# A change to a kernel

A Trainium2 kernel in raw Bass. Each change is traced through the code before it is run; then its result is given, and at the end why.

## The inputs

From the reference program:

~~~python
D_MODEL = 2048
BATCH = 1
SEQ = 256
DEPTH = 2
D_MIX = D_MODEL
ATT_GROUPS = ((128, 1), (512, 4), (2048, 16))
N_ATT_GROUPS = len(ATT_GROUPS)
ATT_WIDTH = D_MIX // 4
ATT_HEAD_DIM = 64
ATT_HEADS = ATT_WIDTH // ATT_HEAD_DIM
ATT_QKV = N_ATT_GROUPS * ATT_WIDTH
ROT_DIM = ATT_HEAD_DIM // 4
ROPE_THETA = 500000.0
ATT_BLOCK = 128
SGU_WIDTH = D_MIX // 4
SGU_GROUPS = 4
SGU_GROUP_DIM = SGU_WIDTH // SGU_GROUPS
SGU_CHUNK = 128
MLSTM_WIDTH = D_MIX - ATT_WIDTH - SGU_WIDTH
MLSTM_HEADS = 4
MLSTM_HEAD_DIM = MLSTM_WIDTH // MLSTM_HEADS
MLSTM_CHUNK = 128
CONV_WIDTH = 4
LN_EPS = 1e-5
SPLIT_SIZES = (
    ATT_QKV, ATT_QKV, ATT_QKV, ATT_WIDTH,
    SGU_WIDTH, SGU_WIDTH, SGU_WIDTH,
    MLSTM_WIDTH, MLSTM_WIDTH, MLSTM_WIDTH,
    MLSTM_WIDTH, MLSTM_WIDTH,
    MLSTM_HEADS, MLSTM_HEADS,
)
D_IN = sum(SPLIT_SIZES)
kernel_name = 'hybrid_dilated_attn_sgu_mlstm_deepnorm'
F32 = jnp.float32
_drawn_inputs = setup_inputs
def setup_inputs(seed: int = 0) -> dict:
    key = jax.random.key(seed)
    ks = jax.random.split(key, 16)
    beta = (8.0 * DEPTH) ** -0.25
    x = jax.random.normal(ks[0], (BATCH, SEQ, D_MODEL), F32)
    positions = jnp.broadcast_to(jnp.arange(SEQ, dtype=jnp.int32)[None, :], (BATCH, SEQ))
    w_in = jax.random.normal(ks[1], (DEPTH, D_MODEL, D_IN), F32) * D_MODEL ** -0.5
    sgu_ln_g = 1.0 + 0.1 * jax.random.normal(ks[2], (DEPTH, SGU_WIDTH), F32)
    sgu_ln_b = 0.1 * jax.random.normal(ks[3], (DEPTH, SGU_WIDTH), F32)
    w_spatial = jax.random.normal(ks[4], (DEPTH, SGU_GROUPS, SGU_CHUNK, SGU_CHUNK), F32) * SGU_CHUNK ** -0.5
    b_spatial = 1.0 + 0.1 * jax.random.normal(ks[5], (DEPTH, SGU_GROUPS, SGU_CHUNK), F32)
    conv_w = jax.random.normal(ks[6], (DEPTH, CONV_WIDTH, 2 * MLSTM_WIDTH), F32) * CONV_WIDTH ** -0.5
    conv_b = 0.01 * jax.random.normal(ks[7], (DEPTH, 2 * MLSTM_WIDTH), F32)
    b_igate = 0.1 * jax.random.normal(ks[8], (DEPTH, MLSTM_HEADS), F32)
    b_fgate = jnp.linspace(3.0, 6.0, MLSTM_HEADS, dtype=F32)[None, :] + 0.1 * jax.random.normal(ks[9], (DEPTH, MLSTM_HEADS), F32)
    head_norm_g = 1.0 + 0.1 * jax.random.normal(ks[10], (DEPTH, MLSTM_WIDTH), F32)
    w_out = jax.random.normal(ks[11], (DEPTH, D_MIX, D_MODEL), F32) * (D_MIX ** -0.5) * beta
    ln_g = 1.0 + 0.1 * jax.random.normal(ks[12], (DEPTH, D_MODEL), F32)
    ln_b = 0.1 * jax.random.normal(ks[13], (DEPTH, D_MODEL), F32)
    return {'x': x, 'positions': positions, 'w_in': w_in, 'sgu_ln_g': sgu_ln_g, 'sgu_ln_b': sgu_ln_b,
            'w_spatial': w_spatial, 'b_spatial': b_spatial, 'conv_w': conv_w, 'conv_b': conv_b,
            'b_igate': b_igate, 'b_fgate': b_fgate, 'head_norm_g': head_norm_g, 'w_out': w_out,
            'ln_g': ln_g, 'ln_b': ln_b}
def setup_inputs(seed=0):
    import zlib
    import numpy as np
    out = dict(_drawn_inputs(seed))
    spreads = {}
    factors = {'sgu_ln_g': 7.908,
     'sgu_ln_b': 8.0,
     'b_spatial': 5.623,
     'conv_b': 8.0,
     'b_igate': 64.0,
     'head_norm_g': 2.72}
    for name, (base, spread) in spreads.items():
        noise = np.random.default_rng([zlib.crc32(name.encode()), seed]).standard_normal(out[name].shape)
        drawn = base * np.exp(spread * noise) if base else spread * noise
        out[name] = __import__('jax').numpy.asarray(drawn.astype(out[name].dtype))
    for name, factor in factors.items():
        out[name] = (out[name] * factor).astype(out[name].dtype)
    return out
~~~

## The kernel

This version passes the check below. Parts that the changes do not touch are left out, as marked.

~~~python
from contextlib import ExitStack
import concourse.bass as bass
from concourse import mybir
F32, F32R, I32 = mybir.dt.float32, mybir.dt.float32r, mybir.dt.int32
ALU, ACT, AX = mybir.AluOpType, mybir.ActivationFunctionType, mybir.AxisListType
P = 128
DEPTH, SEQ, D = 2, 256, 2048
TT = SEQ // P
KT = D // P
BW = 512
KC = 2
CH = KT // KC
RING = 4
GROUPS, HEADS, HD = 3, 8, 64
# ... lines 15 to 19 left out
MH, MD = 4, 256
SG, SGD = 4, 128
NG = 2 * MH
# ... lines 23 to 30 left out
N_LOOP = 1
N_SU, N_SV, N_CONV, N_MV, N_MG1, N_SG, N_OUT = 13, 14, 15, 19, 21, 22, 23
NBLK = 27
Q_GATES, Q_SU, Q_SV, Q_CONV, Q_MV, Q_MG1, Q_SG, Q_OUT = 13, 14, 15, 16, 20, 22, 23, 24
# ... lines 35 to 41 stand in the diff
    def __call__(self, ins):
        self.n += 1
# ... lines 44 to 50 stand in the diff
        def sem(name):
            return ctx.enter_context(nc.semaphore(name))
        w_raw = sb("w_raw", [P, RING, KC, BW])
        w_hi = sb("w_hi", [P, RING, KC, BW], F32R)
        w_lo = sb("w_lo", [P, RING, KC, BW], F32R)
        xT_hi = sb("xT_hi", [P, KT, SEQ], F32R)
        xT_lo = sb("xT_lo", [P, KT, SEQ], F32R)
        xres = sb("xres", [P, TT, D])
# ... lines 59 to 64 stand in the diff
        vA = arena[:, 2048:3072].rearrange("p (t c) -> p t c", t=TT)
        pr = arena[:, 3072:4608].rearrange("p (b h s) -> p b h s", b=2, h=2)
        pT = arena[:, 4608:5376].rearrange("p (h s) -> p h s", h=2)
        og = arena[:, 5376:6400].rearrange("p (t c) -> p t c", t=TT)
        oacc = arena[:, 6400:7424].rearrange("p (t c) -> p t c", t=TT)
# ... lines 70 to 76 stand in the diff
        mask = arena[:, 7424:7808]
        dist, dist_and = decay[:, 0, :].bitcast(I32), decay[:, 1, :].bitcast(I32)
        ident = sb("ident", [P, P])
# ... lines 80 to 86 stand in the diff
        pos_f = sb("pos_f", [P, TT])
        freq = sb("freq", [P, ROT])
# ... lines 89 to 125 left out
        gcol = sb("gcol", [P, 2, TT, MH])
        den = sb("den", [P, 3, TT, MH])
# ... lines 128 to 134 stand in the diff
        w_used = sem("w_used")
        tile1_ps = sem("tile1_ps")
        gates_ps = sem("gates_ps")
        z_act, z_dve = sem("z_act"), sem("z_dve")
        xt_ps, xt_hi, xt_lo = sem("xt_ps"), sem("xt_hi"), sem("xt_lo")
# ... lines 140 to 146 stand in the diff
        mask_set, roped = sem("mask_set"), sem("roped")
        qk_ps, qkT_act, qkT_dve = sem("qk_ps"), sem("qkT_act"), sem("qkT_dve")
        scored, masked, probs = sem("scored"), sem("masked"), sem("probs")
        pT_ps, pT_act, pT_dve = sem("pT_ps"), sem("pT_act"), sem("pT_dve")
        pv_done, og_act, og_dve = sem("pv_done"), sem("og_act"), sem("og_dve")
        mdiff_done, factor_done, merged = sem("mdiff_done"), sem("factor_done"), sem("merged")
        rinv_done = sem("rinv_done")
        wsp_ps, wsp_copied, wsp_done = sem("wsp_ps"), sem("wsp_copied"), sem("wsp_done")
        g_act, g_dve, g_ps, col_ps = sem("g_act"), sem("g_dve"), sem("g_ps"), sem("col_ps")
        decay_dve, decay_act, decay_done = sem("decay_dve"), sem("decay_act"), sem("decay_done")
        gelu_done, sv_stats, sv_root, sv_norm, sv_done = (
            sem("gelu_done"), sem("sv_stats"), sem("sv_root"), sem("sv_norm"), sem("sv_done"))
        sgu_ps, sgu_done = sem("sgu_ps"), sem("sgu_done")
        conv_ps, conv_bias, conv_done, conv_silu = (
            sem("conv_ps"), sem("conv_bias"), sem("conv_done"), sem("conv_silu"))
        ag_silu, mg_silu, mo_sigmoid = sem("ag_silu"), sem("mg_silu"), sem("mo_sigmoid")
        msc_ps, msc_done = sem("msc_ps"), sem("msc_done")
# ... lines 164 to 179 stand in the diff
        def carry_pool():
            at = next(spots)
            nc.gpsimd.tensor_tensor(carried[0:1, at:at + 1], sel[0:1, 0, 0:1], sel[0:1, 0, 0:1], ALU.mult)
        last_out = D // BW - 1
        block = ctx.enter_context(nc.Block())
        @block.sync
        def _(sp):
            for l in range(DEPTH):
# ... lines 188 to 200 left out
                sp.wait_ge(gw_lo_done, l + 1)
                sp.dma_start(gw_raw[:], w_in[l, :, GATES:GATES + NG]
                             .rearrange("(k p) n -> p k n", p=P)).then_inc(gw_landed, 16)
# ... lines 204 to 206 left out
                for n, col in ((N_SU, SU), (N_SV, SV), (N_CONV, MQ), (N_CONV + 1, MQ + 1),
                               (N_CONV + 2, MK), (N_CONV + 3, MK + 1), (N_MV, MV), (N_MV + 1, MV + 1),
                               (N_MG1, MG + 1), (N_SG, SGATE)):
# ... lines 210 to 229 stand in the diff
                            pe.wait_ge(z_act, taken_act(l, q - 2))
                    for c in range(c0, c1):
# ... lines 232 to 270 stand in the diff
                if l == 0:
                    pe.sem_inc(xt_ps, CH)
                    for c in range(CH):
                        if c == 0:
                            first_chunk()
                        else:
# ... lines 277 to 286 stand in the diff
                    qk = l * (GROUPS * 2) + g * 2
                    def head_transposes(which):
# ... lines 289 to 292 left out
                        for m in range(PAIRS):
                            for t in range(TT):
                                at = ((m % 2) * TT + t) * P
                                tr = pe.transpose(ps[4 + 2 * which + m // 2][:, at:at + P],
                                                  z[:, which, t, m * P:(m + 1) * P], ident[:])
                        tr.then_inc(qk_ps, 1)
                    def scores(p):
# ... lines 300 to 304 left out
                        for h in range(2):
# ... lines 306 to 308 left out
                            mm = pe.matmul(ps[4 + h][:, P:3 * P], qT[rows, p, P:2 * P], kT[rows, p, :],
                                           start=True, stop=True)
                        mm.then_inc(scored, 1)
                    def prob_transposes(p):
# ... lines 313 to 315 left out
                        for h in range(2):
                            for i in range(3):
                                tr = pe.transpose(ps[6 + h][:, i * P:(i + 1) * P],
# ... lines 319 to 444 left out
                for h in range(MH):
                    pe.matmul(ps[4][:, h:h + 1], scE[:, h, 0:P], ones[:], start=True, stop=True)
                    pe.matmul(ps[4][:, MH + h:MH + h + 1], scE[:, h, P:2 * P], ones[:], start=True, stop=False)
                    mm = pe.matmul(ps[4][:, MH + h:MH + h + 1], scE[:, h, 2 * P:3 * P], ones[:],
                                   start=False, stop=True)
                mm.then_inc(mden_ps, 1)
                for h in range(MH):
# ... lines 452 to 461 left out
                    mm = pe.matmul(o[:, MD:2 * MD], scE[:, h, 2 * P:3 * P], vM[:, 1, v],
                                   start=False, stop=True)
                    mm.then_inc(mnum_ps, 1)
# ... lines 465 to 469 left out
                first_block(N_OUT, Q_OUT, mix, CH, OUT_ORDER, 2, {
                    2: ((h_done, (l + 1) * MH), (mix_ml, l + 1)),
                    6: ((z_dve, taken_dve(l, Q_SG)),)})
# ... lines 473 to 481 stand in the diff
            A = nc.scalar.activation
            act.dma_start(pos_i[:], positions[0].rearrange("(t p) -> p t", p=P),
# ... lines 484 to 499 stand in the diff
                    for c in range(CH):
                        k = slice(c * KC, (c + 1) * KC)
                        act.wait_ge(xt_landed[c], 16)
                        A(xT_hi[:, k, :], xt_raw[:, k, :], ACT.Copy).then_inc(xt_hi, 1)
                        split(0, c, c + 1)
                    for i in range(XP):
                        c = slice(i * BW, (i + 1) * BW)
# ... lines 507 to 513 stand in the diff
                if l == 0:
                    act.wait_ge(tables, 1)
                    A(sincos[:], ang[:], ACT.Sin).then_inc(tables, 1)
                for g in range(GROUPS):
# ... lines 518 to 520 left out
                    def take(n, s, dst):
                        act.wait_ge(w_used, used(l, n, -1))
                        A(dst, ps[2 * s][:], ACT.Copy).then_inc(z_act, 1)
# ... lines 524 to 527 left out
                    def exponentials(p):
                        act.wait_ge(masked, pair + p + 1)
                        for h in range(2):
                            for t, cols in ((0, slice(0, P)), (1, slice(P, 3 * P))):
                                e = A(pr[:, p % 2, h, cols], pr[:, p % 2, h, cols], ACT.Exp, scale=SCALE,
                                      bias=nmax[:, t, 2 * p + h:2 * p + h + 1],
                                      accum_out=ssum[:, t, 2 * p + h:2 * p + h + 1])
                        e.then_inc(probs, 1)
                    def prob_copy(p):
                        act.wait_ge(pT_ps, pair + p + 1)
                        A(pT[:, 0, :], ps[6][:, 0:3 * P], ACT.Copy).then_inc(pT_act, 1)
                    def output_copy(p):
# ... lines 540 to 545 stand in the diff
                    take(n0 + 1, 1, z[:, 0, 0, :])
                    split(n0 + 1, 4, 8)
# ... lines 548 to 607 left out
                for i in range(4):
# ... lines 609 to 613 left out
                    for hf in range(2):
                        for t in range(2):
                            m = 4 * i + 2 * hf + t
                            y = A(conv_y[:, hf, t, :], ps[4 + hf][:, t * SEQ:(t + 1) * SEQ], ACT.Identity,
                                  bias=cb[:, m:m + 1], scale=cw[:, m, 3:4])
# ... lines 619 to 640 left out
                act.wait_ge(w_used, used(l, N_SG, -1))
                A(mix[:, 0, 3 * BW:4 * BW], ps[0][:], ACT.Silu).then_inc(z_act, 1)
                act.wait_ge(z_dve, taken_dve(l, Q_MG1))
                A(mix[:, 1, 3 * BW:4 * BW], mix[:, 1, 3 * BW:4 * BW], ACT.Silu).then_inc(mg_silu, 1)
# ... lines 645 to 648 left out
                act.wait_ge(w_used, used(l, N_OUT, -1))
                A(mix[:, 0, BW:2 * BW], ps[2][:], ACT.Silu)
                A(mix[:, 1, BW:2 * BW], ps[3][:], ACT.Silu).then_inc(z_act, 1)
# ... lines 652 to 666 stand in the diff
            V = nc.vector
            TS, TTn, STT = V.tensor_scalar, V.tensor_tensor, V.scalar_tensor_tensor
            V.memset(eps[:], EPS)
# ... lines 670 to 672 left out
            V.memset(gw[:].bitcast(F32), 0.0)
            dve.sem_inc(w_lo_done, RING)
            dve.sem_inc(z_dve, 2)
# ... lines 676 to 691 stand in the diff
                def take(n, s, dst):
                    dve.wait_ge(w_used, used(l, n, -1))
                    V.tensor_copy(dst, ps[2 * s + 1][:]).then_inc(z_dve, 1)
                if l == 0:
                    for c in range(CH):
                        k = slice(c * KC, (c + 1) * KC)
                        dve.wait_ge(xt_hi, c + 1)
                        TTn(xT_lo[:, k, :], xt_raw[:, k, :], xT_hi[:, k, :].bitcast(F32), ALU.subtract
# ... lines 700 to 706 stand in the diff
                if l == 0:
                    for r in range(ROT):
                        f = V.memset(freq[:, r:r + 1], float(ROPE_THETA ** (-r / ROT)))
# ... lines 710 to 729 left out
                for g in range(GROUPS):
# ... lines 731 to 737 left out
                    def score_maxima(p):
# ... lines 739 to 751 left out
                        TS(nmax[:, :, 2 * p:2 * p + 2], smax[:, :, 2 * p:2 * p + 2], -SCALE, None,
                           ALU.mult).then_inc(masked, 1)
                    def prob_copy(p):
                        dve.wait_ge(pT_ps, pair + p + 1)
                        V.tensor_copy(pT[:, 1, :], ps[7][:, 0:3 * P]).then_inc(pT_dve, 1)
                    def output_copy(p):
# ... lines 758 to 768 stand in the diff
                    split(n0 + 2, 4, 8)
# ... lines 770 to 925 left out
                TTn(mix[:, :, BW:2 * BW], mix[:, :, BW:2 * BW], su[:], ALU.mult).then_inc(z_dve, 1)
                operand(N_OUT, RING, CH, OUT_ORDER, 4, CH)
                def residual(i, t):
                    if l == 0 and t == (1 if i == last_out else 0):
                        dve.wait_ge(x_landed[i], 16)
                    c = xres[:, t, i * BW:(i + 1) * BW]
                    return STT(c, c, ALPHA, ps[2 * (i % 2) + t][:], ALU.mult, ALU.add)
                def statistics(i, t):
# ... lines 934 to 939 stand in the diff
                    f.then_inc(z_dve, 1)
# ... lines 941 to 974 stand in the diff
            G = nc.gpsimd
            own(G.memset(ident[:], 0.0))
            G.affine_select(out=ident[:], in_=ident[:], compare_op=ALU.not_equal, fill=1.0, base=0,
                            pattern=[[-1, P]], channel_multiplier=1).then_inc(consts, 1)
            own(G.memset(sel[:], 0.0))
            G.affine_select(out=sel[:], in_=sel[:], compare_op=ALU.not_equal, fill=1.0, base=0,
# ... lines 981 to 986 stand in the diff
                f = G.affine_select(out=masks[:, :, cols], in_=masks[:, :, cols], compare_op=ALU.is_ge, fill=NEG,
# ... lines 988 to 993 left out
            own(f)
# ... lines 995 to 1002 stand in the diff
                def row(w, c0, c1):
                    return w[l, c0:c1].partition_broadcast(P)
# ... lines 1005 to 1073 left out
                pool.wait_ge(params, (l + 1) * 16 * N_PARAMS)
# ... lines 1075 to 1080 left out
                f.then_inc(sv_done, 1)
                pool.wait_ge(ag_silu, l + 1)
# ... lines 1083 to 1090 stand in the diff
                own(f)
                pool.wait_ge(mg_silu, (l + 1) * 2)
                for t in range(TT):
# ... lines 1094 to 1105 stand in the diff
    import concourse.bacc as bacc
    from concourse.bass_utils import run_bass_kernel_spmd
    nc = bacc.Bacc("TRN2", target_bir_lowering=False, num_devices=1)
    arrays = {
# ... lines 1110 to 1114 left out
        "w_spatial": np.transpose(w_spatial, (0, 2, 1, 3)),
        "b_spatial": np.transpose(b_spatial, (0, 2, 1)),
# ... lines 1117 to 1122 stand in the diff
            for k, v in arrays.items()]
    out = nc.dram_tensor("out_dram", (1, SEQ, D), F32, kind="ExternalOutput").ap()
# ... lines 1125 to 1127 left out
~~~

## The check

Each version is built for the chip and then run in the instruction-level simulator with its race detector on. The run must end, and the outputs must be finite and agree with the reference within bounds. A version can fail by a data race, a semaphore race, a deadlock, NaN or inf, wrong values, a read of memory that it has not written, or a refusal by the build. The simulator fills memory that was never written with NaN and refuses most reads of bytes that still belong to an earlier tile. The race detector takes semaphore waits and drains, with what follows from them, as order. Queue order serves between TensorE's matmuls and transposes, except in the row-tile case below; on another engine it does not order a compute instruction's write after an earlier compute instruction's read, whatever the distance. It also counts as data races, when nothing orders them, two engines on one PSUM bank and 32-partition quadrant, reads included; two matmuls from different row tiles of one tiling mode into one bank and quadrant; and two Pool instructions in which different Q7 cores both read or both write the same 16 partitions, the cores being counted from each operand's start partition. A wait on an engine's compute instruction covers its earlier compute instructions. Most reads of SBUF or PSUM bytes last written under another tensor's name are refused, padding included.

## Change 1, to the kernel above

~~~diff
--- before.py
+++ after.py
@@ -35,7 +35,9 @@
 QBLK = 28
 OUT_ORDER = (0, 1, 4, 5, 6, 7, 2, 3)
 XP = D // BW
-X_DVE, X_POOL = (3, 4, 5, 5), (0, 0, 1, 3)
+PIECES = ((0, 1), (1, 1), (0, 0), (1, 0), (2, 1), (2, 0), (3, 1), (3, 0))
+UNITS = tuple((c, 1, 2) for c in range(4)) + tuple((c, 0, 1) for c in range(4)) + tuple((c, 0, TT) for c in range(4, CH))
+AHEAD = (0, N_LOOP, N_OUT + XP - 1)
 class Own:
     def __init__(self, eng, sem):
         self.eng, self.sem, self.n = eng, sem, 0
@@ -44,7 +46,7 @@
         ins.then_inc(self.sem, 1)
         self.eng.wait_ge(self.sem, self.n)
 def hybrid_layers(nc, x, x_t, positions, w_in, w_out, gate_bias, sgu_g, sgu_b, w_spatial, b_spatial,
-                  conv_w, conv_b, head_g, ln_g, ln_b, out):
+                  conv_w, conv_b, head_g, ln_g, ln_b, ln_b_t, out):
     with ExitStack() as ctx:
         def sb(name, shape, dt=F32):
             return ctx.enter_context(nc.sbuf_tensor(name, shape, dt))
@@ -59,6 +61,8 @@
         mix = sb("mix", [P, TT, D])
         store = sb("store", [P, 3, TT, BW])
         z = sb("z", [P, 2, TT, BW])
+        with nc.sbuf_tensor("ahead", [P, 2, RING, KC, BW], F32R) as ahead:
+            pass
         arena = sb("arena", [P, 8192])
         qT = arena[:, 0:1024].rearrange("p (m t) -> p m t", m=PAIRS)
         kT = arena[:, 1024:2048].rearrange("p (m t) -> p m t", m=PAIRS)
@@ -70,7 +74,8 @@
         qkT = arena[:, 0:4096].rearrange("p (m t) -> p m t", m=KT)
         vM = arena[:, 4096:6144].rearrange("p (t c) -> p t c", t=TT)
         scE = arena[:, 6144:7680].rearrange("p (h s) -> p h s", h=MH)
-        lngb = arena[:, 0:4096].rearrange("p (a c) -> p a c", a=2)
+        ln_gain = z[:].rearrange("p a t c -> p (a t c)")
+        ln_bias = store[:, 1:3].rearrange("p a t c -> p (a t c)")
         conv_y = sb("conv_y", [P, 2, 2, SEQ])
         decay = sb("decay", [P, MH, 3 * P])
         masks = sb("masks", [P, GROUPS, 3 * P])
@@ -80,7 +85,7 @@
         sel = sb("sel", [MH, MH, P])
         ones = sb("ones", [P, 1])
         eps = sb("eps", [P, 1])
-        carried = sb("carried", [P, 128])
+        carried = sb("carried", [P, 96])
         one = sb("one", [P, 1])
         zeros = sb("zeros", [MH, SEQ])
         pos_i = sb("pos_i", [P, TT], I32)
@@ -128,7 +133,8 @@
         stats = sb("stats", [P, TT, 4, 6])
         mv = sb("mv", [P, TT, 4, 2])
         rstd = sb("rstd", [P, 2, TT, 4])
-        nmean = sb("nmean", [P, TT])
+        spare = sb("spare", [P, 1])
+        lnb_t = sb("lnb_t", [P, DEPTH, KT])
         ps = [ctx.enter_context(nc.psum_tensor(f"ps{i}", [P, BW], F32)) for i in range(8)]
         w_landed = [sem(f"w_landed{i}") for i in range(RING)]
         w_hi_done, w_lo_done = sem("w_hi_done"), sem("w_lo_done")
@@ -140,7 +146,8 @@
         x_landed = [sem(f"x_landed{i}") for i in range(XP)]
         xt_landed = [sem(f"xt_landed{c}") for c in range(CH)]
         pos_landed = sem("pos_landed")
-        gw_landed, params, lngb_landed = sem("gw_landed"), sem("params"), sem("lngb_landed")
+        gw_landed, params = sem("gw_landed"), sem("params")
+        ln_gain_landed, ln_bias_landed, lnb_t_landed = sem("ln_gain_landed"), sem("ln_bias_landed"), sem("lnb_t_landed")
         gw_hi_done, gw_lo_done = sem("gw_hi_done"), sem("gw_lo_done")
         consts, tables = sem("consts"), sem("tables")
         own_dve, own_pool, own_act = sem("own_dve"), sem("own_pool"), sem("own_act")
@@ -164,16 +171,27 @@
         mden_ps, mden_done, mnum_ps, h_done = sem("mden_ps"), sem("mden_done"), sem("mnum_ps"), sem("h_done")
         h_root, h_norm = sem("h_root"), sem("h_norm")
         mix_att, mix_ml = sem("mix_att"), sem("mix_ml")
-        ln_stats, ln_root, ln_rstd, ln_norm = sem("ln_stats"), sem("ln_root"), sem("ln_rstd"), sem("ln_norm")
-        x_dve, x_pool = sem("x_dve"), sem("x_pool")
+        ln_stats, ln_root, ln_rstd = sem("ln_stats"), sem("ln_root"), sem("ln_rstd")
+        centred, scaled, xa_hi, x_full, x_out = (
+            sem("centred"), sem("scaled"), sem("xa_hi"), sem("x_full"), sem("x_out"))
         stored = sem("stored")
         def used(l, n, c):
-            return (l * NBLK + n) * CH + c + 1 + RING
+            return (l * NBLK + n) * CH + c + 1 + 2 * RING
+        def freed(l, n, c):
+            return used(l, n, c - (2 * RING if n in AHEAD else RING))
+        def hi_of(n, c):
+            return ahead[:, 0, c] if n in AHEAD and c < RING else w_hi[:, c % RING]
+        def lo_of(n, c):
+            return ahead[:, 1, c] if n in AHEAD and c < RING else w_lo[:, c % RING]
+        def xt_first(l):
+            return 0 if l == 0 else CH + CH + (l - 1) * (len(UNITS) + CH)
+        def mix_first(l):
+            return xt_first(l) + (len(UNITS) if l else CH)
         def taken_act(l, q):
             return l * Q_OUT + q + 2
         def taken_dve(l, q):
             return l * QBLK + q + 3
-        spots = iter(range(128))
+        spots = iter(range(96))
         def carry_dve():
             at = next(spots)
             return nc.vector.tensor_copy(carried[0:1, at:at + 1], eps[0:1, 0:1])
@@ -210,20 +228,19 @@
                     load(w_in, n, col * BW, plain)
                 for i in range(D // BW):
                     load(w_out, N_OUT + i, i * BW, OUT_ORDER)
-            for t, i, ready, n in ((1, 0, x_dve, 1), (1, 1, x_dve, 2), (0, 0, x_dve, 3), (1, 2, x_pool, 1),
-                                   (0, 1, x_dve, 4), (1, 3, x_pool, 2), (0, 2, x_dve, 5), (0, 3, x_pool, 3)):
-                sp.wait_ge(ready, (DEPTH - 1) * (X_DVE if ready is x_dve else X_POOL)[-1] + n)
-                c = slice(i * BW, (i + 1) * BW)
+            for i, (t, c0) in enumerate(((1, 0), (1, 2 * BW), (0, 0), (0, 2 * BW))):
+                sp.wait_ge(x_out, i + 1)
+                c = slice(c0, c0 + 2 * BW)
                 sp.dma_start(out[0, t * P:(t + 1) * P, c], xres[:, t, c]).then_inc(stored, 16)
-            sp.wait_ge(stored, TT * XP * 16)
+            sp.wait_ge(stored, TT * 2 * 16)
         @block.tensor
         def _(pe):
-            pe.sem_inc(w_used, RING)
+            pe.sem_inc(w_used, 2 * RING)
             pe.wait_ge(consts, 1)
             for _ in range(20):
                 pe.matmul(ps[7][:, 0:P], ident[:], ident[:], start=True, stop=True)
             for l in range(DEPTH):
-                def chunks(n, q, s, c0, c1, order=tuple(range(CH)), tiles=tuple(range(TT))):
+                def chunks(n, q, s, c0, c1, order=tuple(range(CH)), tiles=tuple(range(TT)), done=w_used):
                     if c0 == 0:
                         pe.wait_ge(z_dve, taken_dve(l, q - 2))
                         if 2 <= q < Q_OUT + 2:
@@ -232,39 +249,54 @@
                         pe.wait_ge(w_lo_done, (l * NBLK + n) * CH + c + 1 + RING)
                         for k in range(KC):
                             for t in tiles:
-                                for i, (a, b) in enumerate(((xT_hi, w_hi), (xT_hi, w_lo), (xT_lo, w_hi))):
+                                for i, (a, b) in enumerate(((xT_hi, hi_of(n, c)), (xT_hi, lo_of(n, c)),
+                                                            (xT_lo, hi_of(n, c)))):
                                     mm = pe.matmul(ps[2 * s + t][:], a[:, order[c] * KC + k, t * P:(t + 1) * P],
-                                                   b[:, c % RING, k], start=(c + k + i == 0),
+                                                   b[:, k], start=(c + k + i == 0),
                                                    stop=(c == CH - 1 and k == KC - 1 and i == 2))
-                        mm.then_inc(tile1_ps if tiles == (1,) else w_used, 1)
+                        if done is not None:
+                            mm.then_inc(done, 1)
                 def transposes(src, first, order, u, ready=()):
                     for sm, value in ready:
                         pe.wait_ge(sm, value)
                     if u >= 4:
-                        pe.wait_ge(xt_lo, l * 2 * CH + first + u - 3)
+                        pe.wait_ge(xt_lo, mix_first(l) + u - 3)
                     for k in range(KC):
                         for t in range(TT):
                             at = order[u] * KC + k
                             tr = pe.transpose(ps[4 + u % 4][:, (k * TT + t) * P:(k * TT + t + 1) * P],
                                               src[:, t, at * P:(at + 1) * P], ident[:])
                     tr.then_inc(xt_ps, 1)
+                def unit(l, i):
+                    c, t0, t1 = UNITS[i]
+                    pe.wait_ge(scaled, (l - 1) * len(PIECES) + PIECES.index((c // 2, t0)) + 1)
+                    if i >= 4:
+                        pe.wait_ge(xt_lo, xt_first(l) + i - 3)
+                    at = 0
+                    for k in range(c * KC, (c + 1) * KC):
+                        for t in range(t0, t1):
+                            tr = pe.transpose(ps[4 + i % 4][:, at * P:(at + 1) * P], xres[:, t, k * P:(k + 1) * P],
+                                              ident[:])
+                            at += 1
+                    tr.then_inc(xt_ps, 1)
                 def first_chunk():
                     pe.wait_ge(z_dve, taken_dve(0, -2))
-                    for i, (a, b, ready, count) in enumerate(((xT_hi, w_hi, w_hi_done, 1), (xT_lo, w_hi, xt_lo, 1),
-                                                              (xT_hi, w_lo, w_lo_done, 1 + RING))):
+                    for i, (a, b, ready, count) in enumerate((
+                            (xT_hi, hi_of(0, 0), w_hi_done, 1), (xT_lo, hi_of(0, 0), xt_lo, 1),
+                            (xT_hi, lo_of(0, 0), w_lo_done, 1 + RING))):
                         if i == 0:
                             pe.wait_ge(xt_hi, 1)
                         pe.wait_ge(ready, count)
                         for k in range(KC):
                             for t in range(TT):
-                                mm = pe.matmul(ps[t][:], a[:, k, t * P:(t + 1) * P], b[:, 0, k],
+                                mm = pe.matmul(ps[t][:], a[:, k, t * P:(t + 1) * P], b[:, k],
                                                start=(k + i == 0), stop=False)
                     mm.then_inc(w_used, 1)
                 def first_block(n, q, src, first, order, u0, ready):
                     for u in range(u0, 4):
                         transposes(src, first, order, u, ready.get(u, ()))
                     for c in range(CH):
-                        pe.wait_ge(xt_lo, l * 2 * CH + first + c + 1)
+                        pe.wait_ge(xt_lo, mix_first(l) + c + 1)
                         chunks(n, q, 0, c, c + 1, order)
                         if c + 4 < CH:
                             transposes(src, first, order, c + 4, ready.get(c + 4, ()))
@@ -277,10 +309,29 @@
                             pe.wait_ge(xt_lo, c + 1)
                             chunks(0, 0, 0, c, c + 1)
                 else:
-                    first_block(0, 0, xres, 0, tuple(range(CH)), 0, {
-                        2 * i: ((x_dve, (l - 1) * X_DVE[-1] + X_DVE[i]),) +
-                               (((x_pool, (l - 1) * X_POOL[-1] + X_POOL[i]),) if X_POOL[i] else ())
-                        for i in range(XP)})
+                    def of_tile(c, t):
+                        pe.wait_ge(xt_lo, xt_first(l) + c + (1 if t else 5))
+                        chunks(0, 0, 0, c, c + 1, tiles=(t,), done=w_used if t == 0 else None)
+                    of_tile(0, 1)
+                    of_tile(1, 1)
+                    of_tile(2, 1)
+                    unit(l, 4)
+                    unit(l, 5)
+                    of_tile(3, 1)
+                    unit(l, 6)
+                    unit(l, 7)
+                    of_tile(0, 0)
+                    of_tile(1, 0)
+                    unit(l, 8)
+                    of_tile(2, 0)
+                    unit(l, 9)
+                    of_tile(3, 0)
+                    unit(l, 10)
+                    for c in range(RING, CH):
+                        pe.wait_ge(xt_lo, xt_first(l) + c + 5)
+                        chunks(0, 0, 0, c, c + 1)
+                        if c == RING:
+                            unit(l, 11)
                 for g in range(GROUPS):
                     q0 = g * 4 + 1
                     pair = l * (GROUPS * PAIRS) + g * PAIRS
@@ -473,9 +524,17 @@
                 for i in range(1, last_out):
                     chunks(N_OUT + i, Q_OUT + i, i % 2, 0, CH, OUT_ORDER)
                 last = (N_OUT + last_out, Q_OUT + last_out, last_out % 2)
-                chunks(*last, 0, CH - RING, OUT_ORDER)
-                for t in (1, 0):
-                    chunks(*last, CH - RING, CH, OUT_ORDER, tiles=(t,))
+                chunks(*last, 0, CH, OUT_ORDER, tiles=(1,), done=tile1_ps)
+                if l == DEPTH - 1:
+                    chunks(*last, 0, CH, OUT_ORDER, tiles=(0,))
+                else:
+                    chunks(*last, 0, 3, OUT_ORDER, tiles=(0,))
+                    unit(l + 1, 0)
+                    unit(l + 1, 1)
+                    chunks(*last, 3, 5, OUT_ORDER, tiles=(0,))
+                    unit(l + 1, 2)
+                    unit(l + 1, 3)
+                    chunks(*last, 5, CH, OUT_ORDER, tiles=(0,))
         @block.scalar
         def _(act):
             own = Own(act, own_act)
@@ -484,16 +543,24 @@
                           allow_slow_non_contiguous=True).then_inc(pos_landed, 16)
             act.sem_inc(z_act, 1)
             for l in range(DEPTH):
-                def split(n, c0, c1):
+                def split(n, c0, c1, l=l):
                     for c in range(c0, c1):
                         act.wait_ge(w_landed[c % RING], ((l * NBLK + n) * (CH // RING) + c // RING + 1) * 16)
-                        act.wait_ge(w_used, used(l, n, c - RING))
-                        A(w_hi[:, c % RING], w_raw[:, c % RING], ACT.Copy).then_inc(w_hi_done, 1)
+                        act.wait_ge(w_used, freed(l, n, c))
+                        A(hi_of(n, c), w_raw[:, c % RING], ACT.Copy).then_inc(w_hi_done, 1)
+                def affine(l, i):
+                    c, t0, t1 = UNITS[i]
+                    act.wait_ge(xt_ps, xt_first(l) + i + 1)
+                    for j in range(KC):
+                        k, at = c * KC + j, j * (t1 - t0) * P
+                        f = A(xT_hi[:, k, t0 * P:t1 * P], ps[4 + i % 4][:, at:at + (t1 - t0) * P], ACT.Identity,
+                              bias=lnb_t[:, l - 1, k:k + 1], scale=one[:])
+                    f.then_inc(xa_hi, 1)
                 def operand(n, c0, first, order, u0=0, u1=CH):
                     for u in range(u0, u1):
                         if u >= c0:
                             split(n, u, u + 1)
-                        act.wait_ge(xt_ps, l * 2 * CH + first + u + 1)
+                        act.wait_ge(xt_ps, mix_first(l) + u + 1)
                         A(xT_hi[:, order[u] * KC:(order[u] + 1) * KC, :],
                           ps[4 + u % 4][:].rearrange("p (k t) -> p k t", k=KC), ACT.Copy).then_inc(xt_hi, 1)
                 if l == 0:
@@ -507,7 +574,10 @@
                         act.dma_start(xres[:, :, c], x[0, :, c].rearrange("(t p) n -> p t n", p=P)
                                       ).then_inc(x_landed[i], 16)
                 else:
-                    operand(0, 0, 0, tuple(range(CH)))
+                    for c in range(5, CH):
+                        split(0, c, c + 1)
+                        affine(l, c + 3)
+                    affine(l, len(UNITS) - 1)
                 split(N_LOOP, 0, RING)
                 act.wait_ge(gw_landed, (l + 1) * 16)
                 A(gw_hi[:], gw_raw[:], ACT.Copy).then_inc(gw_hi_done, 1)
@@ -540,6 +610,8 @@
                         act.wait_ge(pv_done, pair + p + 1)
                         A(og[:, :, 2 * p * HD:(2 * p + 1) * HD],
                           ps[6][:, 3 * P:4 * P].rearrange("p (t c) -> p t c", t=TT), ACT.Copy).then_inc(og_act, 1)
+                    if l and g == 1:
+                        act.wait_ge(x_full, l * TT)
                     take(n0, 0, store[:, g, 0, :])
                     split(n0, 4, 8)
                     split(n0 + 1, 0, 4)
@@ -652,15 +724,41 @@
                 operand(N_OUT, RING, CH, OUT_ORDER, 4, CH)
                 for i in range(1, D // BW):
                     split(N_OUT + i, 0, 8)
-                for i, (t, pieces) in enumerate(((1, (2, 3)), (0, (3,)))):
+                A(spare[:], eps[:], ACT.Sqrt)
+                def root(i, t):
                     act.wait_ge(ln_stats, l * TT + i + 1)
                     A(rstd[:, 0, t, 0:1], mv[:, t, 0, 1:2], ACT.Sqrt, bias=eps[:]).then_inc(ln_root, 1)
-                    c = xres[:, t, pieces[0] * BW:D]
-                    own(A(c, c, ACT.Identity, bias=nmean[:, t:t + 1], scale=one[:]))
-                    act.wait_ge(ln_rstd, l * TT + i + 1)
-                    for p in pieces:
-                        c = xres[:, t, p * BW:(p + 1) * BW]
-                        A(c, c, ACT.Copy, scale=rstd[:, 1, t, 0:1]).then_inc(ln_norm, 1)
+                def scale_piece(p, t):
+                    act.wait_ge(ln_rstd, l * TT + (1 if t else 2))
+                    act.wait_ge(centred, l * len(PIECES) + PIECES.index((p, t)) + 1)
+                    c = xres[:, t, p * BW:(p + 1) * BW]
+                    A(c, c, ACT.Copy, scale=rstd[:, 1, t, 0:1]).then_inc(scaled, 1)
+                if l == DEPTH - 1:
+                    root(0, 1)
+                    root(1, 0)
+                else:
+                    split(0, 0, 1, l + 1)
+                    root(0, 1)
+                    scale_piece(0, 1)
+                    split(0, 1, 2, l + 1)
+                    scale_piece(1, 1)
+                    affine(l + 1, 0)
+                    affine(l + 1, 1)
+                    split(0, 2, 4, l + 1)
+                    affine(l + 1, 2)
+                    affine(l + 1, 3)
+                    split(0, 4, 5, l + 1)
+                    root(1, 0)
+                    scale_piece(0, 0)
+                    scale_piece(1, 0)
+                    affine(l + 1, 4)
+                    affine(l + 1, 5)
+                    scale_piece(2, 1)
+                    affine(l + 1, 6)
+                    affine(l + 1, 7)
+                    scale_piece(2, 0)
+                    scale_piece(3, 1)
+                    scale_piece(3, 0)
         @block.vector
         def _(dve):
             own = Own(dve, own_dve)
@@ -676,16 +774,27 @@
             dve.sem_inc(gw_lo_done, 1)
             dve.sem_inc(og_dve, 1)
             for l in range(DEPTH):
-                def split(n, c0, c1):
+                def split(n, c0, c1, l=l):
                     for c in range(c0, c1):
                         dve.wait_ge(w_hi_done, (l * NBLK + n) * CH + c + 1)
-                        TTn(w_lo[:, c % RING], w_raw[:, c % RING], w_hi[:, c % RING].bitcast(F32),
+                        TTn(lo_of(n, c), w_raw[:, c % RING], hi_of(n, c).bitcast(F32),
                             ALU.subtract).then_inc(w_lo_done, 1)
+                def affine(l, i):
+                    if i == 0:
+                        dve.wait_ge(lnb_t_landed, 16)
+                    c, t0, t1 = UNITS[i]
+                    dve.wait_ge(xa_hi, (l - 1) * len(UNITS) + i + 1)
+                    for j in range(KC):
+                        k, at = c * KC + j, j * (t1 - t0) * P
+                        f = STT(xT_lo[:, k, t0 * P:t1 * P], ps[4 + i % 4][:, at:at + (t1 - t0) * P],
+                                lnb_t[:, l - 1, k:k + 1], xT_hi[:, k, t0 * P:t1 * P].bitcast(F32),
+                                ALU.add, ALU.subtract)
+                    f.then_inc(xt_lo, 1)
                 def operand(n, c0, first, order, u0=0, u1=CH):
                     for u in range(u0, u1):
                         if u >= c0:
                             split(n, u, u + 1)
-                        dve.wait_ge(xt_hi, l * 2 * CH + first + u + 1)
+                        dve.wait_ge(xt_hi, (l + 1) * CH + u + 1)
                         k = slice(order[u] * KC, (order[u] + 1) * KC)
                         TTn(xT_lo[:, k, :], ps[4 + u % 4][:].rearrange("p (k t) -> p k t", k=KC),
                             xT_hi[:, k, :].bitcast(F32), ALU.subtract).then_inc(xt_lo, 1)
@@ -700,7 +809,10 @@
                             ).then_inc(xt_lo, 1)
                         split(0, c, c + 1)
                 else:
-                    operand(0, 0, 0, tuple(range(CH)))
+                    for c in range(5, CH):
+                        affine(l, c + 3)
+                        split(0, c, c + 1)
+                    affine(l, len(UNITS) - 1)
                 split(N_LOOP, 0, RING)
                 dve.wait_ge(gw_hi_done, l + 1)
                 TTn(gw_lo[:], gw_raw[:], gw_hi[:].bitcast(F32), ALU.subtract).then_inc(gw_lo_done, 1)
@@ -758,11 +870,19 @@
                         dve.wait_ge(pv_done, pair + p + 1)
                         V.tensor_copy(og[:, :, (2 * p + 1) * HD:(2 * p + 2) * HD],
                                       ps[7][:, 3 * P:4 * P].rearrange("p (t c) -> p t c", t=TT)).then_inc(og_dve, 1)
+                    def unshifted(t):
+                        TTn(xres[:, t, :], xres[:, t, :], ln_bias, ALU.add).then_inc(x_full, 1)
                     take(n0, 0, store[:, g, 1, :])
                     split(n0, 4, 8)
+                    if l and g == 0:
+                        dve.wait_ge(scaled, l * len(PIECES))
+                        dve.wait_ge(ln_bias_landed, l * 16)
+                        unshifted(1)
                     split(n0 + 1, 0, 4)
                     take(n0 + 1, 1, z[:, 0, 1, :])
                     split(n0 + 1, 4, 8)
+                    if l and g == 0:
+                        unshifted(0)
                     transposed(0, qT)
                     split(n0 + 2, 0, 4)
                     take(n0 + 2, 0, z[:, 1, 1, :])
@@ -934,6 +1054,8 @@
                     return V.bn_stats(stats[:, t, i, :], xres[:, t, i * BW:(i + 1) * BW])
                 for i in range(last_out):
                     split(N_OUT + i + 1, 0, 4)
+                    if i == last_out - 1:
+                        split(N_OUT + i + 1, 4, 8)
                     dve.wait_ge(w_used, used(l, N_OUT + i, CH - 1))
                     for t in range(TT):
                         f = residual(i, t)
@@ -941,34 +1063,65 @@
                     dve.wait_ge(z_dve, taken_dve(l, Q_OUT + i))
                     for t in range(TT):
                         statistics(i, t)
-                    split(N_OUT + i + 1, 4, 8)
-                for i, (t, finished, pieces) in enumerate((
-                        (1, (tile1_ps, (l + 1) * RING), 2),
-                        (0, (w_used, used(l, N_OUT + last_out, CH - 1)), 3))):
-                    dve.wait_ge(*finished)
-                    f = residual(last_out, t)
-                    own(f) if t else f.then_inc(z_dve, 1)
-                    if t == 0:
+                    if i < last_out - 1:
+                        split(N_OUT + i + 1, 4, 8)
+                def moments(i, t):
+                    if t == 1:
+                        dve.wait_ge(tile1_ps, (l + 1) * CH)
+                        own(residual(last_out, t))
+                    else:
+                        dve.wait_ge(w_used, used(l, N_OUT + last_out, CH - 1))
+                        residual(last_out, t).then_inc(z_dve, 1)
                         dve.wait_ge(z_dve, taken_dve(l, Q_OUT + last_out))
                     own(statistics(last_out, t))
                     carry_dve()
-                    own(V.bn_aggr(mv[:, t, 0, :], stats[:, t].rearrange("p a b -> p (a b)")))
-                    TS(nmean[:, t:t + 1], mv[:, t, 0, 0:1], -1.0, None, ALU.mult).then_inc(ln_stats, 1)
-                    dve.wait_ge(lngb_landed, (l + 1) * 32)
+                    V.bn_aggr(mv[:, t, 0, :], stats[:, t].rearrange("p a b -> p (a b)")).then_inc(ln_stats, 1)
+                    dve.wait_ge(ln_stats, l * TT + i + 1)
                     carry_dve()
-                    def centred(c):
-                        return STT(xres[:, t, c], xres[:, t, c], mv[:, t, 0, 0:1], lngb[:, 0, c],
-                                   ALU.subtract, ALU.mult)
-                    own(centred(slice(0, BW)))
+                def centre(c, t):
+                    return STT(xres[:, t, c], xres[:, t, c], mv[:, t, 0, 0:1], ln_gain[:, c], ALU.subtract, ALU.mult)
+                def centre_piece(p, t):
+                    centre(slice(p * BW, (p + 1) * BW), t).then_inc(centred, 1)
+                def inverse(i, t):
                     dve.wait_ge(ln_root, l * TT + i + 1)
                     V.reciprocal(rstd[:, 1, t, 0:1], rstd[:, 0, t, 0:1]).then_inc(ln_rstd, 1)
-                    dve.wait_ge(ln_rstd, l * TT + i + 1)
-                    for p in range(pieces):
-                        if p == 1:
-                            own(centred(slice(BW, pieces * BW)))
-                        c = slice(p * BW, (p + 1) * BW)
-                        STT(xres[:, t, c], xres[:, t, c], rstd[:, 1, t, 0:1], lngb[:, 1, c],
-                            ALU.mult, ALU.add).then_inc(x_dve, 1)
+                dve.wait_ge(ln_gain_landed, (l + 1) * 16)
+                if l == DEPTH - 1:
+                    dve.wait_ge(ln_bias_landed, (l + 1) * 16)
+                    for i, t in enumerate((1, 0)):
+                        halves = (slice(0, 2 * BW), slice(2 * BW, D))
+                        moments(i, t)
+                        centre(halves[0], t)
+                        inverse(i, t)
+                        own(centre(halves[1], t))
+                        dve.wait_ge(ln_rstd, l * TT + i + 1)
+                        for c in halves:
+                            STT(xres[:, t, c], xres[:, t, c], rstd[:, 1, t, 0:1], ln_bias[:, c],
+                                ALU.mult, ALU.add).then_inc(x_out, 1)
+                else:
+                    moments(0, 1)
+                    centre_piece(0, 1)
+                    inverse(0, 1)
+                    centre_piece(1, 1)
+                    split(0, 0, 2, l + 1)
+                    affine(l + 1, 0)
+                    affine(l + 1, 1)
+                    split(0, 2, 4, l + 1)
+                    affine(l + 1, 2)
+                    affine(l + 1, 3)
+                    moments(1, 0)
+                    centre_piece(0, 0)
+                    inverse(1, 0)
+                    centre_piece(1, 0)
+                    centre_piece(2, 1)
+                    centre_piece(2, 0)
+                    affine(l + 1, 4)
+                    affine(l + 1, 5)
+                    centre_piece(3, 1)
+                    centre_piece(3, 0)
+                    affine(l + 1, 6)
+                    affine(l + 1, 7)
+                    split(0, 4, 5, l + 1)
         @block.gpsimd
         def _(pool):
             own = Own(pool, own_pool)
@@ -981,6 +1134,7 @@
                             pattern=[[-1, MH], [0, P]], channel_multiplier=1)
             G.iota(dist[:, 0:P], pattern=[[-1, P]], base=0, channel_multiplier=1)
             G.iota(dist[:, P:3 * P], pattern=[[-1, 2 * P]], base=P, channel_multiplier=1).then_inc(consts, 1)
+            pool.dma_start(lnb_t[:], ln_b_t[:]).then_inc(lnb_t_landed, 16)
             pool.wait_ge(tables, 3)
             for cols, base in ((slice(0, P), 0), (slice(P, 3 * P), P)):
                 n = cols.stop - cols.start
@@ -995,8 +1149,7 @@
             pool.sem_inc(merged, 1)
             pool.sem_inc(og_act, 1)
             for l in range(DEPTH):
-                if l:
-                    pool.wait_ge(x_dve, l * X_DVE[-1])
+                pool.wait_ge(w_used, used(l, N_LOOP, RING - 1))
                 carry_pool()
                 def load(dst, src):
                     pool.dma_start(dst, src).then_inc(params, 16)
@@ -1083,8 +1236,7 @@
                 G.tensor_tensor(mix[:, :, 0:BW], mix[:, :, 0:BW], oacc, ALU.mult).then_inc(mix_att, 1)
                 pool.wait_ge(msc_done, (l + 1) * MH)
                 carry_pool()
-                for a, w in enumerate((ln_g, ln_b)):
-                    pool.dma_start(lngb[:, a, :], row(w, 0, D)).then_inc(lngb_landed, 16)
+                pool.dma_start(ln_gain, row(ln_g, 0, D)).then_inc(ln_gain_landed, 16)
                 pool.wait_ge(h_norm, l + 1)
                 for t in range(TT):
                     f = G.tensor_tensor(store[:, 1:3, t, :], store[:, 1:3, t, :], hg[:], ALU.mult)
@@ -1094,12 +1246,9 @@
                     v = mix[:, t, 2 * BW:4 * BW].rearrange("p (a c) -> p a c", a=2)
                     f = G.tensor_tensor(v, v, store[:, 1:3, t, :], ALU.mult)
                 f.then_inc(mix_ml, 1)
-                pool.wait_ge(lngb_landed, (l + 1) * 32)
-                for i, (t, p) in enumerate(((1, 2), (1, 3), (0, 3))):
-                    c = slice(p * BW, (p + 1) * BW)
-                    pool.wait_ge(ln_norm, l * 3 + i + 1)
-                    own(G.tensor_tensor(xres[:, t, c], xres[:, t, c], lngb[:, 0, c], ALU.mult))
-                    G.tensor_tensor(xres[:, t, c], xres[:, t, c], lngb[:, 1, c], ALU.add).then_inc(x_pool, 1)
+                pool.wait_ge(mix_ml, l + 1)
+                carry_pool()
+                pool.dma_start(ln_bias, row(ln_b, 0, D)).then_inc(ln_bias_landed, 16)
 def kernel(x, positions, w_in, sgu_ln_g, sgu_ln_b, w_spatial, b_spatial, conv_w, conv_b,
            b_igate, b_fgate, head_norm_g, w_out, ln_g, ln_b):
     import numpy as np
@@ -1117,6 +1266,7 @@
         "conv_w": np.transpose(np.reshape(conv_w, (DEPTH, 4, KT, P)), (0, 3, 2, 1)),
         "conv_b": np.transpose(np.reshape(conv_b, (DEPTH, KT, P)), (0, 2, 1)),
         "head_g": head_norm_g, "ln_g": ln_g, "ln_b": ln_b,
+        "ln_b_t": np.transpose(np.reshape(ln_b, (DEPTH, KT, P)), (2, 0, 1)),
     }
     arrays = {f"{k}_dram": np.ascontiguousarray(v) for k, v in arrays.items()}
     args = [nc.dram_tensor(k, v.shape, mybir.dt.from_np(v.dtype), kind="ExternalInput").ap()
~~~

### Trace

1. The diff, in order:
   - Constants: `X_DVE`/`X_POOL` go; `PIECES` (8), `UNITS` (12) and `AHEAD` = (0, 1, 26) come.
   - Allocation: `ahead` is opened and closed just before `arena`; the `lngb` view goes; `ln_gain` views `z`, `ln_bias` views `store[:, 1:3]`; `carried` is 96 wide; `nmean` goes; `spare` and `lnb_t` come.
   - Semaphores: `ln_gain_landed`, `ln_bias_landed`, `lnb_t_landed`, `centred`, `scaled`, `xa_hi`, `x_full`, `x_out`.
   - Helpers `used`, `freed`, `hi_of`, `lo_of`, `xt_first`, `mix_first`.
   - SP: four output stores on `x_out`.
   - PE: `unit`, `of_tile`, and block 26 split by token tile.
   - ACT: `affine`, `root`, `scale_piece`.
   - DVE: `affine`, `unshifted`, `moments`, `centre_piece`, `inverse`.
   - Pool: a load of `lnb_t`, a wait on `w_used`, separate gain and bias loads; its normalisation leaves.
   - Host: `ln_b_t`.

2. Does `ahead` fit over `arena`? It is 2·4·2·512·4 = 32768 bytes per partition, and `arena` is 8192·4 = 32768. If the closed allocation is reused, the two coincide. Block 1 uses `ahead`, and `qT` is written only after PE head transposes issued behind block 1. Pool's layer start now waits `used(l, N_LOOP, RING - 1)`, so its arena writes follow block 1's four chunks. Block 26 fills `ahead` after block 25's chunk c, past the mLSTM matmuls that read `qkT`, `vM` and `scE`. Each value read through `ahead` is written through `ahead`. The visible uses close.

3. Slot reuse in `freed`. Block 1, c=0: `used(l,1,-8)` means block 0 chunk 0, the previous user of `ahead` slot 0. Block 1, c=5: block 0 chunk 5, the previous user of `w_hi[1]`. Block 2, c=0: block 1 chunk 4, the previous user of `w_hi[0]`. Block 0 of layer 1, c=0: (27·8)+0-8+1+8 = 217, which is block 26 chunk 0 in the tile-0 pass. Its tile-1 pass is earlier on PE. At the start, `pe.sem_inc(w_used, 2 * RING)` gives 8, and block 0 asks 1 to 8. Closed.

4. Transpose counts. `xt_first(1)` = 16, matching 8 by `pe.sem_inc(xt_ps, CH)` plus 8 mix transposes; `mix_first(0)` = 8, `mix_first(1)` = 16+12 = 28. `xt_lo` follows the same numbers. `xt_hi` counts only 8 for x and 8 per mix, and `operand` on DVE waits `(l + 1) * CH + u + 1`. Bank `ps[4+i%4]` for unit i≥4 waits `xt_first + i - 3`, meaning unit i-4 was consumed. Units 0 to 3 follow `first_block`, which waited for all mix units. Closed.

5. Piece order. ACT scales (0,1), (1,1), (0,0), (1,0), (2,1), (2,0), (3,1), (3,0), exactly `PIECES`; DVE centres in the same order. Unit 0 needs `scaled` 1, unit 4 needs 3, unit 8 needs 6 (which covers (2,1) at 5), and unit 11 needs 8. The values are right.

6. Is `xT_hi` overwritten while block 26 reads it? `affine(1,0)` writes columns 128:256 of k=0,1 after `xt_ps` 17. That transpose follows the entire tile-1 pass on PE. The pending tile-0 pass reads columns 0:128. Tile 0 is rewritten from unit 4 on, after block 26. Closed by `act.wait_ge(xt_ps, xt_first(l) + i + 1)`.

7. Can the tail deadlock? PE runs tile 1 (8 chunks), then tile 0 chunks 0–2, then unit 0, which needs `scaled` 1. ACT reaches it after `split(0,0,1,1)` (needs `w_used` 217, already met) and `root(0,1)` (needs `ln_stats` 1, from `tile1_ps` 8). DVE `inverse(0,1)` needs `ln_root` 1, available. ACT's `split(0,2,4)` needs chunk 3, which follows unit 1, needing only `scaled` 1. DVE `moments(1,0)` needs `w_used` 224, after unit 3, whose `scaled` 2 is already given. Unit 4 needs `scaled` 3, from ACT after `root(1,0)`. In layer 1, chunk c=4 needs `xt_lo` 25, which `affine(1,8)` provides. No cycle is visible.

8. PSUM in the tail: DVE reads `ps[3]` for tile 1 while PE writes `ps[2]`; these are different banks. `of_tile(0,1)` waits `taken_dve(1,-2)` = 29, block 25's take, before rewriting `ps[1]`. Closed.

9. `unshifted` writes `xres` after `scaled` 8 and after DVE's own `affine(1,11)`, which follows `xa_hi` 12 and so all PE transposes. ACT's write of `store[:, 1, 0]` waits `x_full`. DVE's write of `store[:, 1, 1]` follows a `w_used` wait on block 4, which depends on a `z_dve` increment after `unshifted(0)`. ACT writes `z` after `centred` 8. Closed.

10. `lnb_t` is new: who writes it and who waits? The writer is `pool.dma_start(lnb_t[:], ln_b_t[:]).then_inc(lnb_t_landed, 16)`. The readers are ACT `affine` (`bias=lnb_t[:, l - 1, k:k + 1]`) and DVE `affine`. DVE has `if i == 0: dve.wait_ge(lnb_t_landed, 16)`. ACT's `affine` opens with only `act.wait_ge(xt_ps, ...)`. The semaphore is new with this diff, so no left-out unchanged line can wait on it.

11. Does another path order ACT's first read, `affine(1,0)`? It waits `xt_ps` 17. Behind that are PE's block 26 and `scaled` 1; behind those are DVE's `moments(0,1)`, `centre_piece(0,1)` and `inverse(0,1)`. DVE's wait on `lnb_t_landed` comes later, at its own `affine(1,0)`, and that call then waits on `xa_hi`, which ACT's read itself raises. So DVE's wait follows too late for ACT's units 0 to 3. From unit 4 on, PE's progress does not change this for unit 0.

12. Could a later Pool DMA's semaphore cover it? Pool issues the `params` loads afterwards on the same queue, and ACT may have waited for those in left-out lines. The Trainium skill's page on DMA says that two DMAs through the same engine are not ordered and that what an author has is the first DMA's completion semaphore. It also says a semaphore write lands after that SDMA engine's earlier writes, and that a software-generated DMA posts from all 16 engines, so on silicon the load may well have landed. The check, however, takes semaphore waits and drains as order, and no wait on `lnb_t_landed` precedes the read. The load is long finished in time, so the value is probably correct; the missing order remains. This is a write by DMA and a read by ACT of the same SBUF bytes with nothing between them.

13. Remaining places. SP waits `x_out` 1 to 4 in the order DVE raises them, and `stored` needs 4·16 = 64, which matches. `carried` shrinks to 96; the carry calls are partly in left-out lines, so that count cannot be formed. SBUF changes by about -128-8+4+128 bytes before padding, so it is small. `ACT.Identity` with [P,1] bias and scale from PSUM, and `STT` with one PSUM tensor input, are legal.

14. Weighing: the counters, slot rotation and tail schedule hold. The one fault found is ACT's read of `lnb_t` in `affine(1,0)` without a wait on its load; it lies on every schedule's path. The forecast is a data race on `lnb_t` between Pool's DMA and ACT; the doubt is whether a later DMA's wait on the same queue is counted as cover.

Verdict before the run: it fails with a data race (chance of passing: 27 in 100).

### Result

The version passed the check. It also gave the right result on a Trainium2 chip.

## Why change 1 passed

A near version failed with a data race:

~~~text
PsumBankConflict: PSUM bank conflict (core 0): DVE READ(ps4) and the earlier Activation READ(ps4) both use PSUM bank 4, partitions 0-31, and nothing orders them: the earlier instruction is Activation instruction #391 and engine DVE is only synchronized with Activation instructions through #388.
Prior Instruction I-8800 : ACT Activation out=[dt.float32r@xT_hi_set+896:[[4096, 128], [1, 128]]] in=[dt.float32@ps4_set+384:[[512, 128], [1, 128]], dt.float32@lnb_t_set+3:[[32, 128], [1, 1]], dt.float32@one_set:[[1, 128], [1, 1]], 0] func=ActivationFunctionType.Identity  update:S[xa_hi]++1
[cut]
~~~

From that version to this one (the hunks that bear on the fault; 12 others are left out):

~~~diff
--- before.py
+++ after.py
@@ -548,15 +550,16 @@
                         A(hi_of(n, c), w_raw[:, c % RING], ACT.Copy).then_inc(w_hi_done, 1)
                 def affine(l, i):
-                    act.wait_ge(xt_ps, l * 2 * CH + i + 1)
-                    at = 0
-                    for k, t0, t1 in unit_rows(i):
-                        A(xT_hi[:, k, t0 * P:t1 * P], ps[4 + i % 4][:, at * P:(at + t1 - t0) * P], ACT.Identity,
-                          bias=lnb_t[:, l - 1, k:k + 1], scale=one[:]).then_inc(xa_hi, 1)
-                        at += t1 - t0
+                    c, t0, t1 = UNITS[i]
+                    act.wait_ge(xt_ps, xt_first(l) + i + 1)
+                    for j in range(KC):
+                        k, at = c * KC + j, j * (t1 - t0) * P
+                        f = A(xT_hi[:, k, t0 * P:t1 * P], ps[4 + i % 4][:, at:at + (t1 - t0) * P], ACT.Identity,
+                              bias=lnb_t[:, l - 1, k:k + 1], scale=one[:])
+                    f.then_inc(xa_hi, 1)
                 def operand(n, c0, first, order, u0=0, u1=CH):
                     for u in range(u0, u1):
                         if u >= c0:
                             split(n, u, u + 1)
-                        act.wait_ge(xt_ps, l * 2 * CH + first + u + 1)
+                        act.wait_ge(xt_ps, mix_first(l) + u + 1)
                         A(xT_hi[:, order[u] * KC:(order[u] + 1) * KC, :],
                           ps[4 + u % 4][:].rearrange("p (k t) -> p k t", k=KC), ACT.Copy).then_inc(xt_hi, 1)
@@ -776,11 +783,11 @@
                     if i == 0:
                         dve.wait_ge(lnb_t_landed, 16)
-                    at = 0
-                    for j, (k, t0, t1) in enumerate(unit_rows(i)):
-                        dve.wait_ge(xa_hi, (l - 1) * unit_first(CH) + unit_first(i) + j + 1)
-                        f = STT(xT_lo[:, k, t0 * P:t1 * P], ps[4 + i % 4][:, at * P:(at + t1 - t0) * P],
+                    c, t0, t1 = UNITS[i]
+                    dve.wait_ge(xa_hi, (l - 1) * len(UNITS) + i + 1)
+                    for j in range(KC):
+                        k, at = c * KC + j, j * (t1 - t0) * P
+                        f = STT(xT_lo[:, k, t0 * P:t1 * P], ps[4 + i % 4][:, at:at + (t1 - t0) * P],
                                 lnb_t[:, l - 1, k:k + 1], xT_hi[:, k, t0 * P:t1 * P].bitcast(F32),
                                 ALU.add, ALU.subtract)
-                        at += t1 - t0
                     f.then_inc(xt_lo, 1)
                 def operand(n, c0, first, order, u0=0, u1=CH):
~~~

The easiest place to break is the bank that ACT and DVE both read for one unit. ACT `affine` reads `ps[4 + i % 4]` once per `j`, and DVE `affine` then reads the same bank. Here `f.then_inc(xa_hi, 1)` stands after ACT's loop, and DVE's `dve.wait_ge(xa_hi, (l - 1) * len(UNITS) + i + 1)` stands before its own. For unit 0 of layer 1 the value 1 is reached only at ACT's last read, and by the check's statement that wait covers ACT's earlier ones.

The near version raised `xa_hi` per row and let DVE wait with `j + 1` inside its loop. By the message's offsets, its first unit had four rows. The message fits: Activation #391 reads `ps4` at 384 into `xT_hi` at 896, which is row k=3, while DVE was synchronized only through #388, likely row k=0. The message states the rule: two engines on one PSUM bank and partitions 0-31 need an order, reads included. The Trainium skill's PSUM page measures read against read as a real collision on the chip.

`lnb_t` is ordered too: DVE waits on `ln_gain_landed`, whose DMA Pool issues after the `lnb_t` load, before the `centred` steps that lead to ACT's `affine`.

The trace in hindsight. Steps 11 and 12 went wrong. Step 11 listed `moments(0,1)` and `centre_piece(0,1)` behind ACT's first read, but skipped the line ahead of them, `dve.wait_ge(ln_gain_landed, (l + 1) * 16)`. Step 12 then quoted the deciding facts from the DMA page, that the semaphore write lands after every earlier write from its SDMA engine and that a software-generated DMA posts from all 16 engines, and set them aside. Pool issues `lnb_t` first and `ln_gain` later; full completion of the second therefore covers the first, then reaches ACT through `centred`. The detector likely counts it so; the pass fits that. Step 12's closing claim that nothing lies between write and read was false, and step 14 built the forecast of a data race on it.

Step 8 looked only at `ps[3]` against `ps[2]` and at the rewriting of `ps[1]`. ACT and DVE sharing `ps[4 + i % 4]` was never tested, although `f.then_inc(xa_hi, 1)` outside the loop settles it. The numbers 217, 224 and 29 recount correctly.

To carry over. When ACT and DVE both read one PSUM bank in several instructions, check that the wait before DVE's first read covers ACT's last read of the unit. Before calling a GpSimd-issued load unwaited, look for a wait on a later GpSimd DMA that all 16 engines complete.
